# A change to a kernel

A Trainium2 kernel in Tile. Each change is traced through the code before it is run; then its result is given, and at the end why.

## The inputs

From the reference program:

~~~python
D_MODEL = 1024
BATCH = 1
SEQ = 256
DEPTH = 1
ML_HEADS = 4
ML_DQK = 128
ML_DV = 256
CONV_K = 4
RET_HEADS = 4
RET_DQK = 128
RET_DV = 256
ROPE_BASE = 10000.0
CHUNK = 128
N_EXPERTS = 32
TOP_K = 4
D_EXPERT = D_MODEL
SWIGLU_LIMIT = 7.0
SWIGLU_ALPHA = 1.702
EXPERT_BLOCK = 256
EPS = 1e-5
ML_QK_W = ML_HEADS * ML_DQK
ML_V_W = ML_HEADS * ML_DV
RET_QK_W = RET_HEADS * RET_DQK
RET_V_W = RET_HEADS * RET_DV
IN_SIZES = (2 * ML_QK_W, ML_V_W, ML_V_W, 2 * ML_HEADS, RET_QK_W, RET_QK_W, RET_V_W, RET_V_W, D_MODEL, D_MODEL)
D_IN = sum(IN_SIZES)
kernel_name = "hybrid_mlstm_retention_moe_adaln"
_drawn_inputs = setup_inputs
def setup_inputs(seed: int = 0) -> dict:
    key = jax.random.key(seed)
    ks = jax.random.split(key, 24)
    D, L, E, F = D_MODEL, DEPTH, N_EXPERTS, D_EXPERT
    nrm = lambda k, shape, s: jax.random.normal(k, shape, jnp.float32) * s
    x = nrm(ks[0], (BATCH, SEQ, D), 1.0)
    c = nrm(ks[1], (BATCH, D), 1.0)
    offsets = jax.random.randint(ks[2], (BATCH, 1), 0, 1024, dtype=jnp.int32)
    positions = offsets + jnp.arange(SEQ, dtype=jnp.int32)[None, :]
    b_i = -1.0 + nrm(ks[8], (L, ML_HEADS), 0.1)
    b_f = jnp.linspace(3.0, 6.0, ML_HEADS, dtype=jnp.float32)[None, :] + nrm(ks[9], (L, ML_HEADS), 0.1)
    return {
        "x": x,
        "c": c,
        "positions": positions,
        "w_ada": nrm(ks[3], (L, D, 6 * D), 0.5 * D ** -0.5),
        "b_ada": nrm(ks[4], (L, 6 * D), 0.02),
        "norm_mix_g": 1.0 + nrm(ks[5], (L, D), 0.02),
        "w_in": nrm(ks[6], (L, D, D_IN), D ** -0.5),
        "conv_w": nrm(ks[7], (L, CONV_K, 2 * ML_QK_W), CONV_K ** -0.5),
        "conv_b": nrm(ks[10], (L, 2 * ML_QK_W), 0.02),
        "b_if": jnp.concatenate([b_i, b_f], axis=-1),
        "ml_norm_g": 1.0 + nrm(ks[11], (L, ML_V_W), 0.02),
        "ret_norm_g": 1.0 + nrm(ks[12], (L, RET_V_W), 0.02),
        "w_branch_ml": nrm(ks[13], (L, ML_V_W, D), ML_V_W ** -0.5),
        "w_branch_ret": nrm(ks[14], (L, RET_V_W, D), RET_V_W ** -0.5),
        "w_out": nrm(ks[15], (L, D, D), D ** -0.5),
        "norm_ffn_g": 1.0 + nrm(ks[16], (L, D), 0.02),
        "w_router": nrm(ks[17], (L, D, E), D ** -0.5),
        "b_router": nrm(ks[18], (L, E), 0.01),
        "w_gate_up": nrm(ks[19], (L, E, D, 2 * F), D ** -0.5),
        "b_gate_up": nrm(ks[20], (L, E, 2 * F), 0.02),
        "w_down": nrm(ks[21], (L, E, F, D), F ** -0.5),
        "b_down": nrm(ks[22], (L, E, D), 0.02),
        "norm_final_g": 1.0 + nrm(ks[23], (D,), 0.02),
    }
def setup_inputs(seed=0):
    import zlib
    import numpy as np
    out = dict(_drawn_inputs(seed))
    spreads = {}
    factors = {'norm_mix_g': 7.214,
     'conv_b': 64.0,
     'ml_norm_g': 64.0,
     'ret_norm_g': 8.0,
     'norm_ffn_g': 13.699,
     'b_router': 28.898,
     'b_gate_up': 31.96,
     'b_down': 64.0,
     'norm_final_g': 8.572,
     'conv_w': 4.174}
    for name, (base, spread) in spreads.items():
        noise = np.random.default_rng([zlib.crc32(name.encode()), seed]).standard_normal(out[name].shape)
        drawn = base * np.exp(spread * noise) if base else spread * noise
        out[name] = __import__('jax').numpy.asarray(drawn.astype(out[name].dtype))
    for name, factor in factors.items():
        out[name] = (out[name] * factor).astype(out[name].dtype)
    return out
~~~

## The kernel

This version passes the check below. Parts that the changes do not touch are left out, as marked.

~~~python
import math
from contextlib import ExitStack
import numpy as np
import concourse.bass as bass
import concourse.tile as tile
from concourse import mybir
from concourse.bass import ds
from concourse._compat import with_exitstack
F32 = mybir.dt.float32
F32R = mybir.dt.float32r
BF16 = mybir.dt.bfloat16
I32 = mybir.dt.int32
U32 = mybir.dt.uint32
AF = mybir.ActivationFunctionType
OP = mybir.AluOpType
AX = mybir.AxisListType
PSUM = bass.MemoryType.PSUM
D = 1024
T = 256
H = 4
DK = 128
DV = 256
E = 32
K = 4
CAP = 64
EPS = 1e-5
QS = DK ** -0.5
BIG = 3.0e38
ALPHA = 1.702
LIMIT = 7.0
TAIL = ((0, 256), (256, 384), (384, 512))
def const_a(c):
    p = np.arange(128)
    ident = np.eye(128, dtype=np.float32)
    iota = np.broadcast_to(np.arange(1, 65, dtype=np.float32), (128, 64))
    before = (p[:, None] < p[None, :]).astype(np.float32)
    quad = ((p % 32) == 0).astype(np.float32)[:, None]
    thirds = ((p[:, None] % 32 == np.arange(32)[None]) & (p[:, None] < 96)).astype(np.float32)
    return np.ascontiguousarray(np.concatenate([ident, iota, before, quad, c[0].reshape(128, 8), thirds], axis=1))
def const_b():
    s = np.arange(128, dtype=np.float64)
    lg = np.log((1.0 - 2.0 ** (-5.0 - np.arange(H, dtype=np.float32))).astype(np.float64))
    rel = s[None, :] - s[:, None]
    causal = np.where(rel >= 0, 0.0, -1e30)
    decay = np.where(rel[:, None, :] >= 0, np.exp(lg[None, :, None] * np.maximum(rel, 0.0)[:, None, :]), 0.0) * QS
    kdec = np.exp(lg[None, :] * (127.0 - s)[:, None]) * QS
    qdec = np.broadcast_to(np.exp(lg[:, None] * (s + 1.0)[None, :])[None], (128, H, 128))
    inv = np.broadcast_to(10000.0 ** (-np.arange(64) / 64.0), (128, 64))
    parts = [causal, decay.reshape(128, -1), kdec, qdec.reshape(128, -1), inv]
    return np.ascontiguousarray(np.concatenate(parts, axis=1).astype(np.float32))
def rsqrt(nc, dst, v, t):
    nc.scalar.activation(t, v, AF.Sqrt)
    nc.vector.reciprocal(dst, t)
    nc.vector.tensor_mul(t, dst, dst)
    nc.vector.tensor_mul(t, t, v)
    nc.vector.tensor_scalar(t, t, -0.5, 1.5, op0=OP.mult, op1=OP.add)
    nc.vector.tensor_mul(dst, dst, t)
class Weight:
    def __init__(self, tiles, dim=1):
        self.tiles, self.dim = tiles, dim
    def __getitem__(self, at):
        at = list(at) + [slice(None)] * (3 - len(at))
        i = at[self.dim]
        size = (8, 512)[self.dim - 1] // 2
        n, off = divmod(i if isinstance(i, int) else i.start, size)
        at[self.dim] = off if isinstance(i, int) else slice(off, off + i.stop - i.start)
        assert isinstance(i, int) or off + i.stop - i.start <= size
        return self.tiles[n][tuple(at)]
class Pairs:
    def __init__(self, tiles):
        self.tiles = tiles
    def __getitem__(self, at):
        q, k, cs = at
        off = q * 2048 + k % 4 * 512
        return self.tiles[k // 4][:, off + cs.start:off + cs.stop]
class Pieces(Pairs):
    def __getitem__(self, at):
        q, k, cs = at
        width = cs.stop - cs.start
        assert (cs.start, cs.stop) in TAIL
        tile, off = divmod(8 * cs.start, 2048)
        step, row = divmod(k, 512 // width)
        off = (off if tile else 0) * 2 + step * 1024 + q * 512 + row * width
        return self.tiles[tile][:, off:off + width]
@with_exitstack
def block(ctx, tc, I, out, dbg=None):
    nc = tc.nc
    pe, dve, act, pool, sp = nc.tensor, nc.vector, nc.scalar, nc.gpsimd, nc.sync
    dbg = dbg or (lambda name, ap: None)
    cst = ctx.enter_context(tc.tile_pool(name="cst", bufs=1))
    bctx = ExitStack()
    big = bctx.enter_context(tc.tile_pool(name="big", bufs=1))
    def sb(pool_, shape, name, dt=F32, tag=None, bufs=None):
        return pool_.tile(shape, dt, name=name, tag=tag or name, bufs=bufs)
    def f32v(ap):
        return ap.bitcast(F32)
    NAMES = ("W0", "W1", "W2", "W3", "Z", "U3", "U5", "U6", "U1", "U2", "U4")
    ready = {f"W{i}{h}": 0 for i in range(4) for h in "ab"}
    MORE = {"U1": 4, "U2": 8, "U4": 8}
    for name in NAMES:
        for h in "ba":
            size = 2048 + (MORE.get(name, 0) if h == "a" else 0)
            big.tile([128, size], F32, name=f"first{name}{h}", tag=name + h)
    clock = [0]
    def region(tag, shape, name, dt=F32):
        return big.tile(shape, dt, name=name, tag=tag)
    def free(*tags):
        for tag in tags:
            ready[tag] = clock[0] + 0.5
    def place(tags, name, dim=1):
        clock[0] += 1
        for tag in tags:
            if tag in ready:
                ready[tag] = clock[0]
        half = [128, 4, 512] if dim == 1 else [128, 8, 256]
        return Weight([region(tag, half, name + h) for tag, h in zip(tags, "ab")], dim)
    def whole():
        return {n: max(ready[n + "a"], ready[n + "b"]) for n in NAMES if n + "a" in ready and n + "b" in ready}
    def oldest():
        free = whole()
        name = min(free, key=lambda n: (free[n], n))
        return [name + "a", name + "b"]
    def flat(t):
        return t.rearrange("p a b -> p (a b)")
    def wslot(src, name, dim=1):
        w = place(oldest(), name, dim)
        for i, t in enumerate(w.tiles):
            sp.dma_start(flat(t), src(i))
        return w
    LO, HI = slice(0, 4), slice(4, 8)
# ... lines 131 to 153 left out
    BADA, GMIX, GFFN, CW, CB, GML, GRET, GFIN = 0, 48, 56, 64, 96, 104, 112, 120
    def row_of(col8, dst, name, psum):
        for hf in range(2):
            p = psum(f"{name}{hf}")
            for q in range(4):
                k = hf * 4 + q
                pe.transpose(p[:, q * 128:(q + 1) * 128], col8[:, k:k + 1].to_broadcast([128, 128]), ident)
            act.activation(dst[:, hf * 512:(hf + 1) * 512], p, AF.Copy)
    ps = ctx.enter_context(tc.tile_pool(name="ps", bufs=2, space=PSUM))
    mm, tr, at = (lambda name, tag=tag, bufs=bufs: ps.tile([128, 512], F32, name=name, tag=tag, bufs=bufs)
                  for tag, bufs in (("mm", 4), ("tr", 2), ("at", 2)))
    def row_sum(row, z):
        p = tr(f"rs{z}")
        pe.matmul(p, ones, row[:, z * 512:(z + 1) * 512], start=True, stop=True)
        act.activation(row[:, z * 512:(z + 1) * 512], p, AF.Copy)
    def bias(p, e, n, rows=slice(0, CAP), c0=0, c1=512):
        pe.matmul(p[rows, :c1 - c0], id3[:, e:e + 1].to_broadcast([96, CAP]), bex[:, n, c0:c1], start=True, stop=False, skip_group_check=True)
    with ExitStack() as mctx:
        m2 = mctx.enter_context(tc.tile_pool(name="rout", bufs=1))
        m = mctx.enter_context(tc.tile_pool(name="mix", bufs=1))
        parts_h, parts_l = (region("Z" + h, [128, 2048], "parts" + h, F32R) for h in "ab")
        steps_ = {"h": 0, "l": 0}
        def part_of(which, shape):
            i = steps_[which] % 4 * 512
            steps_[which] += 1
            t = (parts_h if which == "h" else parts_l)[:, i:i + 512]
            return t.rearrange("p (a b) -> p a b", a=shape[1])
# ... lines 181 to 183 left out
        def t2(name):
            ring[0] += 1
            i = ring[0] % 3 * 512
            return U6b[:, i:i + 512]
        wada = {}
        def load_ada(j, tag, q):
            if j not in wada:
                wada[j] = place(["U2a", "U1b"] if j == 1 else [tag + "a", tag + "b"], f"wada{j}", 2)
            for i in range(2):
                cs = slice(i * 1024, (i + 1) * 1024)
                sp.dma_start(flat(wada[j].tiles[q])[:, cs], ada(j)(q)[:, cs])
        wfirst = [place([f"W{z}a", f"W{z}b"], f"wfirst{z}") for z in range(3)]
        def load_first(z, s):
            h, cs = s // 2, slice(s % 2 * 1024, (s % 2 + 1) * 1024)
            sp.dma_start(flat(wfirst[z].tiles[h])[:, cs], win(z)(h)[:, cs])
        sp.dma_start(ca, I["const_a"])
        U2b = region("U2b", [128, 1988], "U2b")
        hfs = [U2b[:, i * 256:(i + 1) * 256] for i in range(3)]
        cb = U2b[:, 768:1988]
        rv = cb[:, 0:128]
        sp.dma_start(rv, I["rows"])
        for t in range(2):
            sp.dma_start(x[:, t], I["x"][0, t * 128:(t + 1) * 128])
        SCALE = ((2, "U3", 0), (2, "U3", 1), (3, "W3", 0), (3, "W3", 1))
        SHIFT = ((0, "U4", 0), (0, "U4", 1), (1, "U2a", 0), (1, "U2a", 1))
# ... lines 209 to 216 left out
            if s < 3:
                load_ada(*SHIFT[s + 1])
        clock[0] = 1
        for i, z in enumerate((3, 0, 1, 2)):
            ready.update({f"W{z}a": i, f"W{z}b": i})
        csil = sb(m, [128, 8], "csil")
        crep = cb[:, 128:384].rearrange("p (k r) -> p k r", k=8)
        mod = sb(m, [128, 48], "mod")
        pool.memset(tri[:, 1], 1.0)
        def ada_cols(j, part, rhs, c0=0, n=4):
            p2 = tr(f"adac{j}{c0}")
            for q in range(n):
                pe.matmul(p2[:, q:q + 1], part[:, q * 128:(q + 1) * 128], rhs, start=True, stop=True)
            i = 4 * j + c0
            dve.tensor_add(mod[:, i:i + n], p2[:, :n], cols[:, BADA + i:BADA + i + n])
        def ada_mm(j, tag, q):
            p = tr(f"ada{j}{q}")
            for r in range(2):
                for g in range(4):
                    k = r * 4 + g
                    pe.matmul(p[g * 32:(g + 1) * 32, :256], crep[:, k], wada[j][:, k, q * 256:(q + 1) * 256],
                              start=r == 0, stop=r == 1)
            part = t2(f"part{j}{q}")
            dve.tensor_copy(part[:, :128], p[:, :128])
            act.activation(part[:, 128:256], p[:, 128:256], AF.Copy)
            return lambda: ada_cols(j, part, quad, 2 * q, 2)
        def row_seed(dst, off):
            pool.memset(dst, 0.0)
            sp.dma_start(dst[0:1], I["b_ada"][:, off:off + D])
        def ada_dve(js):
            for j in js:
                w = wslot(ada(j), f"wada{j}")
                row = {4: gm, 5: gm, 10: gf, 11: gf}.get(j)
                if row is not None:
                    part = row[:, (j % 2) * 512:(j % 2 + 1) * 512]
                else:
                    part = U6b[:, 1536:2048]
                for k in range(8):
                    if k or row is not None:
                        dve.scalar_tensor_tensor(part, w[:, k], csil[:, k:k + 1], part, op0=OP.mult, op1=OP.add)
                    else:
                        dve.tensor_scalar(part, w[:, 0], csil[:, 0:1], None, op0=OP.mult)
                    yield
                if row is None:
                    ada_cols(j, part, ones[:, 0:1])
        row_seed(gf, 5 * D)
        later = ada_dve([6, 7, 8, 9, 4, 5, 10, 11])
        def some(n):
            for _ in range(n):
                next(later, None)
        U1a = region("U1a", [128, 2052], "U1a")
        Cs = U1a[:, 0:1028].rearrange("p (h d) -> p h d", h=H)
        EX = U1a[:, 1028:2052]
        nSf = region("U2a", [128, 2056], "nS")
        nS = nSf.rearrange("p (c h d) -> p c h d", c=2, h=H)
        U1b = region("U1b", [128, 1920], "U1b")
        kw = U1b[:, 0:512].rearrange("p (h j) -> p h j", h=H)
        qi = U1b[:, 512:1024].rearrange("p (h j) -> p h j", h=H)
        SR = U1b[:, 1024:1280]
        gc = U1b[:, 1280:1536].rearrange("p (c q) -> p c q", c=2)
        cs_ = U1b[:, 1536:1664].rearrange("p (t i) -> p t i", t=2)
        sn_ = U1b[:, 1664:1920].rearrange("p (t s i) -> p t s i", t=2, s=2)
        U3a = region("U3a", [128, 2048], "U3a")
        U3b = region("U3b", [128, 2048], "U3b")
        U4a = region("U4a", [128, 2056], "U4a")
        vE = U4a.rearrange("p (c h d) -> p c h d", c=2, h=H)
        rvv = region("U4b", [128, 2, D], "rvv")
        hH, hL = (region("U5" + h, [128, 8, T], "h" + h, F32R) for h in "ab")
        def split_high(w, name):
            wh = part_of("h", w.shape)
            act.activation(wh, w, AF.Copy)
            return w, wh, name
        def split_low(w, wh, name):
            wl = part_of("l", w.shape)
            dve.tensor_sub(wl, w, f32v(wh))
            return wh, wl
        def split(w, name):
            return split_low(*split_high(w, name))
        def products1(o, k, part, a, i=0):
            wh, wl = part
            for t in range(2):
                tk = slice(t * 128, (t + 1) * 128)
                pe.matmul(o[t], a[0][:, k, tk], wh[:, i], start=k == 0, stop=False)
                pe.matmul(o[t], a[0][:, k, tk], wl[:, i], start=False, stop=False)
                pe.matmul(o[t], a[1][:, k, tk], wh[:, i], start=False, stop=k == 7)
        def products(o, w, name, a, row=None, cs=slice(0, 512)):
            n = cs.stop - cs.start
            per = 512 // n
            for q in range(0, 8, per):
                wq = w[:, q:q + per, cs]
                if row is not None:
                    dve.tensor_tensor(wq, wq, row.rearrange("p (o n) -> p o n", o=1).to_broadcast([128, per, n]), op=OP.mult)
                part = split(wq, f"{name}q{q}")
                for i in range(per):
                    products1(o, q + i, part, a, i)
        def proj1(src, name, a):
            w = wslot(src, name)
            o = [mm(f"{name}_p{t}") for t in range(2)]
            products(o, w, name, a)
            return o
        def productsT(o, k, part):
            wh, wl = part
            for b in range(4):
                dst = o[b // 2][:, (b % 2) * 256:(b % 2 + 1) * 256]
                cs = slice(b * 128, (b + 1) * 128)
                st = k == 0 and b % 2 == 0
                pe.matmul(dst, wh[:, 0, cs], hH[:, k], start=st, stop=False, skip_group_check=True)
                pe.matmul(dst, wl[:, 0, cs], hH[:, k], start=False, stop=False, skip_group_check=True)
                pe.matmul(dst, wh[:, 0, cs], hL[:, k], start=False, stop=k == 7, skip_group_check=True)
        hh = (hH, hL)
        qT, kT = (U3a[:, z * 1024:(z + 1) * 1024].rearrange("p (h j) -> p h j", h=H) for z in range(2))
        r1 = sb(m, [128, 3, 2], "r1")
        xn = y
        msc = sb(m, [128, 8], "msc")
        xnT = U1a[:, 0:8 * T].rearrange("p (k j) -> p k j", k=8)
        wq0, wq1, wv0 = wfirst
        def scale(s):
            ks = slice(2 * s, 2 * s + 2)
            dve.scalar_tensor_tensor(msc[:, ks], mod[:, 8 + 2 * s:10 + 2 * s], 1.0,
                                     cols[:, GMIX + 2 * s:GMIX + 2 * s + 2], op0=OP.add, op1=OP.mult)
        def modulated(k):
            hf = hfs[k % 3]
            dve.tensor_scalar(hf, xnT[:, k], msc[:, k:k + 1], mod[:, k:k + 1], op0=OP.mult, op1=OP.add)
            act.activation(hH[:, k], xnT[:, k], AF.Identity, bias=mod[:, k:k + 1], scale=msc[:, k:k + 1])
            dve.tensor_sub(hL[:, k], hf, f32v(hH[:, k]))
        pool.memset(vE[:, :, :, DV:DV + 1], 1.0)
        wif = sb(m, [128, 8, 8], "wif")
        sp.dma_start(flat(wif), I["wif"])
        bif = sb(m, [128, 1], "bif")
        for q in range(2):
            sp.dma_start(bif[q * 32:q * 32 + 4], I["b_if"][0, q * 4:q * 4 + 4].rearrange("(a o) -> a o", o=1))
        post = sb(m, [128, 2], "post", I32)
        sp.dma_start(post, I["positions"][0].rearrange("(t p) -> p t", p=128))
        causal = cb[:, 0:128]
        decay = cb[:, 128:640]
        kdec = cb[:, 640:644]
        qdec = cb[:, 644:1156]
        inv = cb[:, 1156:1220]
        wifs = sb(m, [128, 2, 416], "wifs", F32R, tag="gm")
        pool.memset(f32v(wifs), 0.0)
        EX4 = EX.rearrange("p (c h j) -> p c h j", c=2, h=H)
        EX2 = EX.rearrange("p (c hj) -> p c hj", c=2)
        G = nSf[:, 0:6 * T].rearrange("p (i j) -> p i j", i=6)
        rqk = [U3b[:, z * 1024:(z + 1) * 1024].rearrange("p (t h j) -> p t h j", t=2, h=H) for z in range(2)]
        held = {}
        def advance(steps, n=1):
            for _ in range(n if steps else 0):
                next(steps, None)
        def chain_of(*gens):
            for g in gens:
                yield from g
        def both(*gens):
            gens = list(gens)
            while gens:
                gens = [g for g in gens if next(g, 0) is None]
                yield
        def slow(gen):
            for _ in gen:
                yield
                yield
        def conv(z):
            cv = {}
            def taps(b):
                o = oqk[z]
                src = o[b // 2][:, (b % 2) * 256:(b % 2 + 1) * 256]
                return z * 4 + b, src, lambda j: cols[:, CW + j * 8 + z * 4 + b:CW + j * 8 + z * 4 + b + 1]
            for b in range(6):
                if b < 4:
                    c8, src, tap = taps(b)
                    cv[b] = hfs[c8 % 3]
                    act.activation(cv[b], src, AF.Identity, bias=cols[:, CB + c8:CB + c8 + 1], scale=tap(3))
                if b > 1:
                    act.activation((qT, kT)[z][:, b - 2], cv[b - 2], AF.Silu)
                if 0 < b < 5:
                    c8, src, tap = taps(b - 1)
                    for j in range(3):
                        d = 3 - j
                        dve.scalar_tensor_tensor(cv[b - 1][:, d:], src[:, :T - d], tap(j), cv[b - 1][:, d:], op0=OP.mult, op1=OP.add)
                    yield
        def gate_weights():
            step = lambda part, q: wifs[:, part, q * 32:q * 32 + 288].rearrange("p (k c) -> p k c", c=36)[:, :, 0:4]
            for q in range(2):
                s = slice(q * 4, q * 4 + 4)
                act.activation(step(0, q), wif[:, :, s], AF.Copy)
                dve.tensor_sub(step(1, q), wif[:, :, s], f32v(step(0, q)))
        def gate_products():
            fi = held["fi"] = tr("fi")
            for k in range(8):
                wifh, wifl = (wifs[:, i, 36 * k:36 * k + 128] for i in range(2))
                pe.matmul(fi[:, :T], wifh, hH[:, k], start=k == 0, stop=False)
                pe.matmul(fi[:, :T], wifl, hH[:, k], start=False, stop=False)
                pe.matmul(fi[:, :T], wifh, hL[:, k], start=False, stop=k == 7)
        def tables():
            posf = sb(m, [128, 2], "posf")
            dve.tensor_copy(posf, post)
            ang = t2("ang").rearrange("p (i j) -> p i j", i=4)
            for t in range(2):
                dve.tensor_scalar(ang[:, 0, t * 64:(t + 1) * 64], inv, posf[:, t:t + 1], None, op0=OP.mult)
            MAGIC = 12582912.0
            C1 = 6.28125
            C2 = float(np.float32(np.float32((2 * math.pi - C1) * 2 ** 21).astype(np.int32) / 2.0 ** 21))
            C3 = float(np.float32(2 * math.pi - C1 - C2))
            dve.tensor_scalar(ang[:, 1], ang[:, 0], 1.0 / (2 * math.pi), MAGIC, op0=OP.mult, op1=OP.add)
            dve.tensor_scalar(ang[:, 1], ang[:, 1], MAGIC, None, op0=OP.subtract)
            for cc in (C1, C2, C3):
                dve.scalar_tensor_tensor(ang[:, 0], ang[:, 1], -cc, ang[:, 0], op0=OP.mult, op1=OP.add)
            PI = 3.1415925
            dve.tensor_scalar(ang[:, 0], ang[:, 0], PI, -PI, op0=OP.min, op1=OP.max)
            two = lambda ap: ap.rearrange("p (t i) -> p t i", t=2)
            act.activation(sn_[:, :, 1], two(ang[:, 0]), AF.Sin)
            act.activation(ang[:, 2], ang[:, 0], AF.Sin, scale=0.5)
            yield
            dve.tensor_mul(ang[:, 3], ang[:, 2], ang[:, 2])
            dve.tensor_scalar(cs_, two(ang[:, 3]), -2.0, 1.0, op0=OP.mult, op1=OP.add)
            dve.tensor_scalar(sn_[:, :, 0], sn_[:, :, 1], -1.0, None, op0=OP.mult)
        def gates():
            fi = held["fi"]
            fr, hd = slice(32, 36), slice(0, 4)
            f_, u_, w_, l_, c_ = (G[fr, i] for i in range(5))
            on = G[fr, 5]
            pool.memset(on, 1.0)
            pool.memset(SR, 0.0)
            dve.tensor_scalar(f_, fi[fr, :T], bif[fr], None, op0=OP.add)
            dve.scalar_tensor_tensor(u_, f_, -1.0, f_, op0=OP.mult, op1=OP.max)
            act.activation(u_, u_, AF.Exp, scale=-1.0)
            yield
            dve.tensor_scalar(w_, u_, 1.0, None, op0=OP.add)
            act.activation(l_, w_, AF.Ln)
            dve.scalar_tensor_tensor(c_, w_, 1.0, u_, op0=OP.subtract, op1=OP.subtract, reverse1=True)
            dve.reciprocal(w_, w_)
            dve.tensor_mul(c_, c_, w_)
            yield
            dve.tensor_add(l_, l_, c_)
            dve.scalar_tensor_tensor(f_, f_, 0.0, l_, op0=OP.min, op1=OP.subtract)
            acum = U1a[0:4, 0:1024].rearrange("p (i j) -> p i j", i=4)
            a_, g_, M_, mt_ = (acum[:, i] for i in range(4))
            mp = sb(m, [4, 2], "mp")
            for c in range(2):
                cs = slice(c * 128, (c + 1) * 128)
                dve.tensor_tensor_scan(a_[:, cs], on[:, cs], f_[:, cs], initial=0.0, op0=OP.mult, op1=OP.add)
            dve.scalar_tensor_tensor(g_, fi[hd, :T], bif[hd], a_, op0=OP.add, op1=OP.subtract)
            yield
            dve.tensor_tensor_scan(M_[:, :128], g_[:, :128], g_[:, :128], initial=0.0, op0=OP.max, op1=OP.max)
            dve.tensor_add(mp[:, 0:1], a_[:, 127:128], M_[:, 127:128])
            dve.tensor_tensor_scan(M_[:, 128:], g_[:, 128:], g_[:, 128:], initial=mp[:, 0:1], op0=OP.max, op1=OP.max)
            dve.tensor_scalar(mp[:, 1:2], M_[:, 127:128], -1.0, None, op0=OP.mult)
            dve.tensor_add(mt_, a_, M_)
            dve.tensor_copy(SR[0:4], M_)
            dve.tensor_copy(SR[32:36], g_)
            act.activation(SR[64:68], mt_, AF.Exp, scale=-1.0)
            act.activation(SR[96:100, :128], g_[:, :128], AF.Exp, bias=mp[:, 1:2])
            act.activation(SR[96:100, 128:], M_[:, 128:], AF.Exp, bias=mp[:, 0:1], scale=-1.0)
        def gates_to_columns():
            gp = tr("gcp")
            for c in range(2):
                pe.transpose(gp[:, c * 128:(c + 1) * 128], SR[:, c * 128:(c + 1) * 128], ident)
            dve.tensor_copy(gc, gp[:, :256].rearrange("p (c q) -> p c q", c=2))
            yield
        def values(z, o):
            for t in range(2):
                act.activation(vE[:, t, 2 * z:2 * z + 2, :DV], o[t].rearrange("p (h d) -> p h d", h=2), AF.Copy)
        def weights_of_scores():
            for hp in range(2):
                p = at(f"Mb{hp}")
                for q in range(2):
                    h = 2 * hp + q
                    pe.matmul(p[:, q * 256:(q + 1) * 256], ident[:, h:h + 1].to_broadcast([128, 128]), SR,
                              start=True, stop=True)
                held[hp] = p
            yield
            for hp in range(2):
                for q in range(2):
                    h = 2 * hp + q
                    for c in range(2):
                        dve.scalar_tensor_tensor(EX4[:, c, h], held[hp][:, q * 256 + c * 128:q * 256 + (c + 1) * 128],
                                                 gc[:, c, 32 + h:33 + h], causal, op0=OP.subtract, op1=OP.min, reverse0=True)
                yield
            for c in range(2):
                act.activation(EX2[:, c], EX2[:, c], AF.Exp)
            p = tr("kTr")
            for h in range(H):
                pe.transpose(p[:, h * 128:(h + 1) * 128], kT[:, h, :128], ident)
            dve.tensor_tensor(kw, p.rearrange("p (h j) -> p h j", h=H),
                              gc[:, 0, 96:100].rearrange("p (h o) -> p h o", o=1).to_broadcast([128, H, 128]), op=OP.mult)
            yield
            for c in range(2):
                cs = slice(c * 128, (c + 1) * 128)
                p = at(f"S{c}")
                for h in range(H):
                    pe.matmul(p[:, h * 128:(h + 1) * 128], kT[:, h, cs], qT[:, h, cs], start=True, stop=True)
                dve.scalar_tensor_tensor(EX2[:, c], p, QS, EX2[:, c], op0=OP.mult, op1=OP.mult)
                yield
            p = at("qib")
            for h in range(H):
                pe.matmul(p[:, h * 128:(h + 1) * 128], ident[:, 96 + h:97 + h].to_broadcast([128, 128]), SR[:, 128:],
                          start=True, stop=True)
            dve.scalar_tensor_tensor(qi, p.rearrange("p (h j) -> p h j", h=H), QS, qT[:, :, 128:], op0=OP.mult, op1=OP.mult)
        def scores():
            for h in range(H):
                p = at(f"Cs{h}")
                pe.matmul(p[:, :DV + 1], kw[:, h], vE[:, 0, h], start=True, stop=True)
                act.activation(Cs[:, h], p[:, :DV + 1], AF.Copy)
                if h % 2:
                    yield
            for c in range(2):
                for h in range(H):
                    p = at(f"num{c}{h}")
                    pe.matmul(p[:, :DV + 1], EX4[:, c, h], vE[:, c, h], start=True, stop=c == 0)
                    if c:
                        pe.matmul(p[:, :DV + 1], qi[:, h], Cs[:, h], start=False, stop=True)
                    act.activation(nS[:, c, h], p[:, :DV + 1], AF.Copy)
                    if c or h % 2:
                        yield
        def rotated(z):
            for t in range(2):
                o = held[f"rqk{z}"][t]
                tt = t2(f"rt{z}{t}").rearrange("p (h s i) -> p h s i", h=H, s=2)
                ov = o.rearrange("p (h s i) -> p h s i", h=H, s=2)
                dst = rqk[z][:, t].rearrange("p h (s i) -> p (h s) i", s=2)
                dve.tensor_tensor(dst, o.rearrange("p (g i) -> p g i", i=64),
                                  cs_[:, t:t + 1].to_broadcast([128, 8, 64]), op=OP.mult)
                yield
                for s in range(2):
                    dve.tensor_tensor(tt[:, :, s], ov[:, :, 1 - s],
                                      sn_[:, t, s:s + 1].to_broadcast([128, H, 64]), op=OP.mult)
                yield
                dve.tensor_add(dst, dst, tt.rearrange("p h s i -> p (h s) i"))
                yield
        def projections():
            names = ("v1", "rqk0", "rqk1", "rv0")
            parts = {}
            for i in range(32 + 3):
                if i < 32:
                    name, k = names[i // 8], i % 8
                    parts[i] = split(held["w" + name][:, k:k + 1], f"{name}q{k}")
                i -= 3
                if i >= 0:
                    name, k = names[i // 8], i % 8
                    if k == 0:
                        held[name] = [(mm if i > 7 else at)(f"{name}_p{t}") for t in range(2)]
                    products1(held[name], k, parts.pop(i), hh)
                    if i == 7:
                        values(1, held["v1"])
                    yield i
        engines = {e.engine for e in (pe, dve, act)}
        with tc.manual_schedule(engines=engines):
# ... lines 563 to 578 left out
            def turned(k2):
                p = xp[k2] = tr(f"hT{k2}") if k2 > 1 else mm(f"hT{k2}")
                for q in range(2):
                    for t in range(2):
                        k = k2 * 2 + q
                        pe.transpose(p[:, q * 256 + t * 128:q * 256 + (t + 1) * 128], xn[:, t, k * 128:(k + 1) * 128], ident)
            def copied(k2):
                d, p = xnT[:, 2 * k2:2 * k2 + 2], xp[k2].rearrange("p (q j) -> p q j", q=2)
                if k2 % 2:
                    dve.tensor_copy(d, p)
                else:
                    act.activation(d, p, AF.Copy)
            busy = tr("busy")
            for _ in range(16):
                pe.matmul(busy[:, :128], ones, ones, start=True, stop=True)
            col = ada_mm(*SCALE[0])
            turned(0)
            copied(0)
            col()
            scale(0)
            shift = ada_mm(*SHIFT[0])
            p0 = [split(wq0[:, 0:1], "qk0q0")]
            turned(1)
            shift()
            for k in range(2):
                turned(2 + k)
                modulated(k)
                if k == 0:
                    p0.append(split(wq0[:, 1:2], "qk0q1"))
            for k in range(1, 4):
                copied(k)
            oqk = [[mm(f"qk{z}p{t}") for t in range(2)] for z in range(2)]
            ov0 = [at(f"v0_p{t}") for t in range(2)]
            for s in range(4):
                ks = (2 * s, 2 * s + 1)
                p1 = [split(wq1[:, k:k + 1], f"qk1q{k}") for k in ks]
                for k, part in zip(ks, p0):
                    productsT(oqk[0], k, part)
                if s < 3:
                    scol = ada_mm(*SCALE[s + 1])
                else:
                    act.activation(warm, csil[:, 0:1], AF.Silu)
                    gate_weights()
                    side = conv(0)
                p2 = [split(wv0[:, k:k + 1], f"v0q{k}") for k in (ks[:1] if s < 3 else ks)]
                for k, part in zip(ks, p1):
                    productsT(oqk[1], k, part)
                if s == 3:
                    advance(side, 9)
                else:
                    p2.append(split(wv0[:, ks[1]:ks[1] + 1], f"v0q{ks[1]}"))
                    scol()
                    scale(s + 1)
                    shift = ada_mm(*SHIFT[s + 1])
                products1(ov0, ks[0], p2[0], hh)
                if s < 3:
                    p0 = [split(wq0[:, k:k + 1], f"qk0q{k}") for k in (2 * s + 2, 2 * s + 3)]
                    shift()
                    for k in (2 * s + 2, 2 * s + 3):
                        modulated(k)
                products1(ov0, ks[1], p2[1], hh)
        with tc.manual_schedule(engines={pe.engine}):
            held["wv1"] = wslot(win(3), "v1")
            sp.dma_start(cb, I["const_b"])
            for z in range(2):
                held[f"wrqk{z}"] = wslot(win(6 + z), f"rqk{z}")
            held["wrv0"] = wslot(win(8), "rv0")
            gate_products()
            main = projections()
            values(0, ov0)
            side = chain_of(gates(), slow(conv(1)), tables(), gates_to_columns(), weights_of_scores(), scores())
            for i in main:
                if i == 15:
                    side = both(side, rotated(0))
                if i == 23:
                    side = both(side, rotated(1))
                if i > 0:
                    advance(side)
            advance(side, 99)
            dbg("qT", qT)
            dbg("kT", kT)
            dbg("SR", SR)
            dbg("EX", EX4)
            dbg("Cs", Cs)
            dbg("nS", nS)
        gm = sb(m, [128, D], "gm")
        row_seed(gm, 2 * D)
        def layernorm(src, name, den):
            st = sb(m, [128, 8, 6], f"st{name}", tag="st")
            mv = sb(m, [128, 8, 2], f"mv{name}", tag="mv")
            for c in range(2):
                for h in range(H):
                    dve.bn_stats(st[:, c * 4 + h], src[:, c, h, :DV])
                    dve.bn_aggr(mv[:, c * 4 + h], st[:, c * 4 + h])
            sc = sb(m, [128, 8], f"sc{name}", tag="lnsc")
            if den is not None:
                r2 = sb(m, [128, 8], f"r2{name}", tag="lnr2")
                dve.tensor_mul(r2, den, den)
                dve.tensor_mul(r2, r2, mv[:, :, 1])
                dve.tensor_scalar(sc, r2, EPS, None, op0=OP.add)
            else:
                dve.tensor_scalar(sc, mv[:, :, 1], EPS, None, op0=OP.add)
            rs = sb(m, [128, 2, 8], f"rs{name}", tag="lnrs")
            rsqrt(nc, rs[:, 0], sc, rs[:, 1])
            sc = rs[:, 0]
            if den is not None:
                dve.tensor_mul(sc, sc, den)
            for c in range(2):
                for h in range(H):
                    i = c * 4 + h
                    dve.tensor_scalar(src[:, c, h, :DV], src[:, c, h, :DV], mv[:, i, 0:1], sc[:, i:i + 1],
                                      op0=OP.subtract, op1=OP.mult)
        rq, rk = rqk
        dbg("rq", rq)
        dbg("rk", rk)
        den = sb(m, [128, 2, H], "den")
        dv = nS[:, :, :, DV]
        dve.tensor_scalar(den, dv, -1.0, None, op0=OP.mult)
        dve.tensor_tensor(den, den, dv, op=OP.max)
        dve.tensor_tensor(den, den, gc[:, :, 64:68], op=OP.max)
        den = den.rearrange("p c h -> p (c h)")
        dve.reciprocal(den, den)
        layernorm(nS, "m", den)
        brow = sb(m2, [128, E], "brow")
        sp.dma_start(brow, bass.AP(tensor=I["b_router"].tensor, offset=I["b_router"].offset, ap=[[0, 128], [1, E]]))
        wr = sb(m2, [128, 8, E], "wr")
        sp.dma_start(flat(wr), I["wr"])
        braw = [sb(m2, [rows, 512], f"braw{rows}") for rows in (128, 64)]
        sp.dma_start(braw[0], I["bgu"])
        for n in range(2):
            sp.dma_start(braw[1][n * 32:(n + 1) * 32], I["b_down"][0, :, n * 512:(n + 1) * 512])
        def expert_biases():
            dve.tensor_copy(id3, ca[:96, 329:361])
            for j, r in enumerate(braw):
                b3 = sb(m2, [r.shape[0], 3, 512], f"b3{j}", BF16)
                for i in range(3):
                    act.activation(b3[:, i], r, AF.Copy)
                    if i < 2:
                        dve.tensor_sub(r, r, b3[:, i])
                    for n in range(r.shape[0] // 32):
                        act.dma_start(bex[i * 32:(i + 1) * 32, 4 * j + n], b3[n * 32:(n + 1) * 32, i])
# ... lines 720 to 757 left out
        dbg("rS", rS)
        free("U1a", "U1b", "U2b")
        layernorm(rS, "r", None)
        def gated(src, off, func, name):
            for z in range(2):
                o = proj1(win(off + z), f"{name}{z}", hh)
                for t in range(2):
                    s = t2(f"sg{name}{z}{t}")
                    act.activation(s, o[t], func)
                    for q in range(2):
                        d = src[:, t, 2 * z + q, :DV]
                        dve.tensor_mul(d, d, s[:, q * DV:(q + 1) * DV])
                some(6)
# ... lines 771 to 846 left out
        def gate_sum(i):
            if i == 0:
                gsum[:] = [mm(f"gsum{h}") for h in range(2)]
            p = gsum[i // 2][:, i % 2 * 256:(i % 2 + 1) * 256]
            pe.matmul(p, ones, gf[:, i * 256:(i + 1) * 256], start=True, stop=True)
            act.activation(gf[:, i * 256:(i + 1) * 256], p, AF.Copy)
        for z in range(2):
            w = wslot(wb(z), f"wout{z}", dim=1 + z)
            for c0, c1 in ((0, 256), (256, 512)) if z else ((0, 512),):
# ... lines 856 to 860 left out
                if part == 2:
                    loads.enter_context(tc.manual_schedule(engines={sp.engine}))
                    chain.enter_context(tc.manual_schedule(engines={pe.engine}))
                for t in range(2):
# ... lines 865 to 910 left out
        for _ in range(5):
# ... lines 912 to 916 left out
    pairs = ctx.enter_context(tc.tile_pool(name="pairs", bufs=1, reuse_waits="tile"))
    queue = sorted(NAMES, key=lambda n: (whole()[n], n))
    def pair_tile(tag, name):
        return pairs.tile([128, 4096 + MORE.get(tag, 0)], F32, name=name, tag=tag)[:, :4096]
    for name in NAMES:
        pair_tile(name, f"pair{name}")
    def home(name):
        tag = queue.pop(0)
        queue.append(tag)
        return pair_tile(tag, name)
    s = tmp = ctx.enter_context(tc.tile_pool(name="moe", bufs=2, reuse_waits="tile"))
    yacc = None
    def weights():
        ws = sb(s, [128, 2], "ws", bufs=1)
        for t in range(2):
            act.activation(wm[:, t], lg[:, t, :E], AF.Exp, bias=negm[:, t:t + 1])
        dve.tensor_mul(wm, wm, mask)
        dve.tensor_reduce(ws, wm, axis=AX.X, op=OP.add)
        dve.reciprocal(ws, ws)
        dve.tensor_tensor(wm, wm, ws.rearrange("p (t o) -> p t o", o=1).to_broadcast([128, 2, E]), op=OP.mult)
        dbg("wm", wm)
    def blocks():
        p = at("cnt")
        pe.matmul(p[:, :E], tri[:, 1], mask[:, 0], start=True, stop=False)
        pe.matmul(p[:, :E], tri[:, 1], mask[:, 1], start=False, stop=True)
        nbf = sb(s, [1, 2, E], "nbf", bufs=1)
        dve.tensor_scalar(nbf[:, 0], p[0:1, :E], float(CAP), None, op0=OP.is_gt)
        for b in range(2, T // CAP):
            dve.tensor_scalar(nbf[:, 1], p[0:1, :E], float(b * CAP), None, op0=OP.is_gt)
            dve.tensor_add(nbf[:, 0], nbf[:, 0], nbf[:, 1])
        dve.tensor_copy(nb[:, :E], nbf[:, 0])
        dve.tensor_reduce(nbf[:, 1, 0:1], nbf[:, 0], axis=AX.X, op=OP.add)
        dve.tensor_copy(nb[:, E:E + 1], nbf[:, 1, 0:1])
    def gather(pair):
        oh = s.tile([128, 2, 2, CAP], F32, name=f"oh{pair}", tag="oh", bufs=1)
# ... lines 952 to 955 left out
        xg = s.tile([128, 8, 128], F32, name=f"xg{pair}", tag="xg", bufs=1)
# ... lines 957 to 971 left out
    def combiner(pair):
        ow = tmp.tile([128, 2, 2, CAP], F32, name=f"ow{pair}", tag="ow", bufs=1)
# ... lines 974 to 977 left out
        ohT = tmp.tile([128, T], F32R, name=f"ohT{pair}", tag="ohT", bufs=1)
        wsl = tmp.tile([128, 1], F32, name=f"wsl{pair}", tag="wsl", bufs=2)
        def turn():
            p = tr(f"cwp{pair}")
            for t in range(2):
                pe.transpose(p[:, t * 128:(t + 1) * 128], ow[:, t].rearrange("p q s -> p (q s)"), ident)
            dve.tensor_scalar(ohT, p[:, :T], 0.0, None, op0=OP.is_gt)
            dve.tensor_reduce(wsl, p[:, :T], axis=AX.X, op=OP.add)
        return ohT, wsl, turn
    def swiglu(p, a, name, r=128):
        v = p[:r].rearrange("p (z f) -> p z f", z=2)
        g = tmp.tile([128, 256], F32, name=f"g{name}", tag="swg")
        sg = tmp.tile([128, 256], F32, name=f"sg{name}", tag="sws")
        dve.tensor_scalar(g[:r], v[:, 0], LIMIT, None, op0=OP.min)
        act.activation(sg[:r], g[:r], AF.Sigmoid, scale=ALPHA)
        dve.tensor_scalar(a[:r], v[:, 1], LIMIT, -LIMIT, op0=OP.min, op1=OP.max)
        dve.scalar_tensor_tensor(a[:r], a[:r], 1.0, g[:r], op0=OP.add, op1=OP.mult)
        dve.tensor_mul(a[:r], a[:r], sg[:r])
    o = []
    def finish(base, c0, c1, src):
        if c0 == 0:
            o[:] = [s.tile([128, D], F32, name="o0", tag="xg", bufs=1), gno[:, 1]]
# ... lines 1000 to 1019 left out
        for t in range(2):
# ... lines 1021 to 1023 left out
            dve.scalar_tensor_tensor(o[t][:, c0:], x2[:, t, c0:], r, gn[:, c0:], op0=OP.mult, op1=OP.mult)
            (sp, act)[t].dma_start(out[0, t * 128:(t + 1) * 128], o[t])
    FIN = (0, 512, 768, 896)
    NP = E // 2
    def block_of(src, name, step=2048):
        tiles = [home(f"{name}{h}") for h in "ab"]
        for h in range(2):
            for c in range(0, 2048, step):
                cut = lambda ap: ap.rearrange("p (q c) -> p q c", q=2)[:, :, c:c + step] if step < 2048 else ap
                sp.dma_start(cut(tiles[h]), cut(src[h]))
        return Pairs(tiles)
    def gu(pair, n):
        return block_of(I["w1"][pair, n], f"gu{pair}{n}")
    def dn(pair, n):
        return block_of(I["w2"][pair, n], f"dn{pair}{n}", 1024 if pair == NP - 1 else 2048)
    yacc = [[mm(f"ya{t}{n}") for n in range(2)] for t in range(2)]
    waiting = []
    def fill():
        while waiting:
            waiting.pop(0)()
# ... lines 1044 to 1047 left out
    for pair in range(NP):
        last = pair == NP - 1
        def activated(n, p):
            a = tmp.tile([128, 256], F32, name=f"a{pair}{n}", tag="swa")
            swiglu(p, a, f"{pair}{n}")
            def turn(aT):
                p = tr(f"aTp{pair}{n}")
                for q in range(2):
                    pe.transpose(p[:, q * 128:(q + 1) * 128], a[:, q * 128:(q + 1) * 128], ident)
                act.activation(aT[:, 2 * n:2 * n + 2].rearrange("p k s -> p (k s)"), p[:, :256], AF.Copy)
            waiting.append(lambda: turn(aT))
        for n in range(4):
# ... lines 1060 to 1072 left out
            if n == 0:
                aT = tmp.tile([128, 8, 128], F32, name=f"aT{pair}", tag="aT", bufs=1)
# ... lines 1075 to 1084 left out
        for n in range(2):
            cuts = ((0, 512),)
            if last and n:
                cuts = TAIL
                w = Pieces([home(f"tail{h}") for h in "ab"])
                for h in range(2):
                    for c in range(0, 4096, 1024):
                        sp.dma_start(w.tiles[h][:, c:c + 1024], I["tail"][h, :, c:c + 1024])
            else:
                w = dn(pair, n)
            for c0, c1 in cuts:
# ... lines 1096 to 1107 left out
                yp = tmp.tile([128, 512], F32, name=f"yp{pair}{n}{c0}", tag=f"yp{'h' if c0 == 256 else ''}", bufs=1)[:, :c1 - c0]
                dve.scalar_tensor_tensor(yp, p[:, :c1 - c0], wsl, gf[:, cs], op0=OP.mult, op1=OP.mult)
                if last and n:
                    def ended(c0, c1, yp, ohT):
                        y2 = tr(f"y2{c0}").rearrange("p (t c) -> p t c", t=2)
                        for t in range(2):
                            pe.matmul(y2[:, t, :c1 - c0], f32v(ohT[:, t * 128:(t + 1) * 128]), yp, start=True, stop=True)
                        finish(x2, 512 + c0, 512 + c1, [y2[:, t, :c1 - c0] for t in range(2)])
                    waiting.append(lambda c0=c0, c1=c1, yp=yp, ohT=ohT: ended(c0, c1, yp, ohT))
                    continue
                parts = [tmp.tile([128, 512], F32R, name=f"yp{h}{pair}{n}", tag=f"yp{h}", bufs=1) for h in "hl"]
                act.activation(parts[0], yp, AF.Copy)
                dve.tensor_sub(parts[1], yp, f32v(parts[0]))
                def combine(pair, n, ohT, parts):
                    for t in range(2):
                        for i, part in enumerate(parts):
                            pe.matmul(yacc[t][n], ohT[:, t * 128:(t + 1) * 128], part, start=pair == i == 0,
                                      stop=i == 1 and pair >= NP - 2, skip_group_check=True)
# ... lines 1126 to 1137 left out
    with tc.If(more > 0):
        zero = s.tile([128, 128], F32, name="zero", tag="oh", bufs=1)
# ... lines 1140 to 1143 left out
        def beyond(pr, q):
            of = lambda ap: ap.rearrange("p t (r q) -> p t r q", q=2)[:, :, ds(pr, 1), q].rearrange("p t o -> p (t o)")
            one = lambda ap: ap.rearrange("p (r q) -> p r q", q=2)[:, ds(pr, 1), q]
            def load(name, n):
                w = home(f"{name}{n}{q}").rearrange("p (k c) -> p k c", k=8)
                for h in range(2):
                    src = I[{"gux": "w1", "dnx": "w2"}[name]][ds(pr, 1), n, h, :, q * 2048:(q + 1) * 2048]
                    sp.dma_start(flat(w[:, 4 * h:4 * h + 4]), src.rearrange("o p c -> (o p) c"))
                return w
            pcur = s.tile([128, 2], F32, name="pcur", tag="pcur", bufs=1)
            wcur = s.tile([128, 2], F32, name="wcur", tag="wcur", bufs=1)
            sel = s.tile([96, CAP], BF16, name="selx", tag="selx", bufs=1)
# ... lines 1156 to 1159 left out
            with tc.For_i(0, n_e, 1) as b:
                dve.tensor_scalar(pcur, pcur, float(-CAP), None, op0=OP.add)
                oh = s.tile([128, 2, CAP], F32, name="ohx", tag="oh", bufs=1)
                ow = tmp.tile([128, 2, CAP], F32, name="owx", tag="ow", bufs=1)
# ... lines 1164 to 1166 left out
                cwT = tmp.tile([CAP, T], F32, name="cwTx", tag="swa")
# ... lines 1168 to 1171 left out
                xg = s.tile([128, 8, CAP], F32, name="xgx", tag="xg", bufs=1)
# ... lines 1173 to 1180 left out
                aT = tmp.tile([128, 8, CAP], F32, name="aTx", tag="aT", bufs=1)
                for n in range(4):
# ... lines 1183 to 1187 left out
                    a = tmp.tile([128, 256], F32, name=f"ax{n}", tag="swa")
# ... lines 1189 to 1193 left out
                for n in range(2):
# ... lines 1195 to 1200 left out
                    yp = tmp.tile([CAP, 512], F32, name=f"ypx{n}", tag="yp", bufs=1)
# ... lines 1202 to 1211 left out
_INS = ["x", "positions", "b_ada", "b_if", "b_router", "b_down"]
_ROWS = ["b_ada", "norm_mix_g", "norm_ffn_g", "conv_w", "conv_b", "ml_norm_g", "ret_norm_g", "norm_final_g"]
def halves(w, dim=1, rows="kp"):
    *lead, _, cols = w.shape
    w = w.reshape(*lead, *((8, 128) if rows == "kp" else (128, 8)), cols // 512, 512)
    n = len(lead)
    k, p, b, c = (n, n + 1, n + 2, n + 3) if rows == "kp" else (n + 1, n, n + 2, n + 3)
    w = w.transpose(*range(n), b, p, k, c)
    if dim == 1:
        w = w.reshape(*lead, cols // 512, 128, 2, 2048).swapaxes(-2, -3)
    else:
        w = w.reshape(*lead, cols // 512, 128, 8, 2, 256).transpose(*range(n + 1), n + 3, n + 1, n + 2, n + 4)
    return np.ascontiguousarray(w.reshape(*lead, cols // 512, 2, 128, 2048))
def apart(a):
    return a.reshape(*a.shape[:-1], -1, 256, 2).swapaxes(-1, -2).reshape(a.shape)
def arranged(inputs):
    I = {n: np.asarray(a) for n, a in inputs.items()}
    arrays = {n: np.ascontiguousarray(I[n]) for n in _INS}
    arrays["const_a"] = const_a(I["c"])
    arrays["const_b"] = const_b()
    arrays["rows"] = np.concatenate([I[n].reshape(-1, 128) for n in _ROWS])
    win = I["w_in"][0]
# ... lines 1234 to 1258 left out
def kernel(**inputs):
# ... lines 1260 to 1263 left out
    I = {}
    feed = {}
    for n, a in arrays.items():
        feed[f"in_{n}"] = a
        I[n] = nc.dram_tensor(f"in_{n}", a.shape, mybir.dt.from_np(a.dtype), kind="ExternalInput").ap()
    o = nc.dram_tensor("out_0", (1, T, D), F32, kind="ExternalOutput").ap()
# ... lines 1270 to 1274 left out
~~~

## The check

Each version is built for the chip and then run in the instruction-level simulator with its race detector on. The run must end, and the outputs must be finite and agree with the reference within bounds. A version can fail by a data race, a semaphore race, a deadlock, NaN or inf, wrong values, a read of memory that it has not written, or a refusal by the build. The simulator fills memory that was never written with NaN and refuses most reads of bytes that still belong to an earlier tile. Tile gives a tile its slot at its first write; tiles of one tag take their slots in the order in which the code first writes them, while other ready work may be reordered; a deadlock over slots is found when the kernel is built. The race detector takes semaphore waits and drains, with what follows from them, as order. Queue order serves between TensorE's matmuls and transposes, except in the row-tile case below; on another engine it does not order a compute instruction's write after an earlier compute instruction's read, whatever the distance. It also counts as data races, when nothing orders them, two engines on one PSUM bank and 32-partition quadrant, reads included; two matmuls from different row tiles of one tiling mode into one bank and quadrant; and two Pool instructions in which different Q7 cores both read or both write the same 16 partitions, the cores being counted from each operand's start partition. A wait on an engine's compute instruction covers its earlier compute instructions. Most reads of SBUF or PSUM bytes last written under another tensor's name are refused, padding included.

## Change 1, to the kernel above

~~~diff
--- before.py
+++ after.py
@@ -274,8 +274,9 @@
         qi = U1b[:, 512:1024].rearrange("p (h j) -> p h j", h=H)
         SR = U1b[:, 1024:1280]
         gc = U1b[:, 1280:1536].rearrange("p (c q) -> p c q", c=2)
-        cs_ = U1b[:, 1536:1664].rearrange("p (t i) -> p t i", t=2)
-        sn_ = U1b[:, 1664:1920].rearrange("p (t s i) -> p t s i", t=2, s=2)
+        rot = sb(m, [128, 384], "rot")
+        cs_ = rot[:, 0:128].rearrange("p (t i) -> p t i", t=2)
+        sn_ = rot[:, 128:384].rearrange("p (t s i) -> p t s i", t=2, s=2)
         U3a = region("U3a", [128, 2048], "U3a")
         U3b = region("U3b", [128, 2048], "U3b")
         U4a = region("U4a", [128, 2056], "U4a")
@@ -351,7 +352,8 @@
         decay = cb[:, 128:640]
         kdec = cb[:, 640:644]
         qdec = cb[:, 644:1156]
-        inv = cb[:, 1156:1220]
+        inv = sb(m, [128, 64], "inv")
+        sp.dma_start(inv, I["const_b"][:, 1156:1220])
         wifs = sb(m, [128, 2, 416], "wifs", F32R, tag="gm")
         pool.memset(f32v(wifs), 0.0)
         EX4 = EX.rearrange("p (c h j) -> p c h j", c=2, h=H)
@@ -637,6 +639,9 @@
                     for k in (2 * s + 2, 2 * s + 3):
                         modulated(k)
                 products1(ov0, ks[1], p2[1], hh)
+                if s == 1:
+                    for _ in tables():
+                        pass
         with tc.manual_schedule(engines={pe.engine}):
             held["wv1"] = wslot(win(3), "v1")
             sp.dma_start(cb, I["const_b"])
@@ -646,7 +651,7 @@
             gate_products()
             main = projections()
             values(0, ov0)
-            side = chain_of(gates(), slow(conv(1)), tables(), gates_to_columns(), weights_of_scores(), scores())
+            side = chain_of(gates(), slow(conv(1)), gates_to_columns(), weights_of_scores(), scores())
             for i in main:
                 if i == 15:
                     side = both(side, rotated(0))
~~~

### Trace

1. Hunks, in order.
 - Hunk 1: `cs_` and `sn_` leave `U1b[:, 1536:1920]` for a new tile `rot` [128, 384] F32, own tag, pool `m`.
 - Hunk 2: `inv` stops being `cb[:, 1156:1220]`. It becomes a [128, 64] tile in `m`, loaded on SP from `I["const_b"][:, 1156:1220]`.
 - Hunk 3: `tables()` is run to its end at `s == 1`, inside the block that schedules PE, DVE and ACT manually. It touches `posf`, `post`, `inv`, one `t2` slot of `U6b`, and `rot`.
 - Hunk 4: `tables()` leaves the side chain, which loses one yield.

2. Is the column slice of `inv` right? `const_b` concatenates causal 128, decay 4·128 = 512, kdec 4, qdec 512, inv 64. The starts are 0, 128, 640, 644, 1156, and the end is 1220. So 1156:1220 is exactly the 64 frequencies, 256 bytes per row for 128 rows. The source is a DRAM input, the destination is SBUF, both are fp32 and SP issues the copy. It is legal, and it gives the values that the old view held.

3. Why could the old `inv` not be read this early, and does any trace of it remain? `cb = U2b[:, 768:1988]` holds `rv` and `crep` in the first block, and `sp.dma_start(cb, I["const_b"])` comes only in the second. A read at `s == 1` through the old view would have met other data. In the new code `inv` is a tile of its own, written by its own DMA, which precedes the read in program order, so Tile sees a read after write. `cb` is still loaded whole for `causal`, `decay`, `kdec` and `qdec`.

4. The same question for `cs_` and `sn_`. `place(["U2a", "U1b"] if j == 1 ...)` puts `wada[1]` into the U1b slot. SHIFT entries 2 and 3 use j = 1. At `s == 1`, `ada_mm(*SHIFT[2])` reads it, and at `s == 2`, `ada_mm(*SHIFT[3])` reads it again. A table in U1b at `s == 1` would have needed the slot before its last reader. `rot` has a tag that nothing else printed takes, so its first write, the first `Sin`, waits on no release.

5. Coverage of `rot`. `cs_` is columns 0:128 and `dve.tensor_scalar(cs_, ...)` writes all of it. `sn_` is 128:384 as (t, s, i) = 2·2·64 = 256 columns. `act.activation(sn_[:, :, 1], ...)` writes s = 1 and the last `dve.tensor_scalar(sn_[:, :, 0], ...)` writes s = 0. All 384 columns are written under the name `rot`. `rotated` reads `cs_[:, t:t + 1]` and `sn_[:, t, s:s + 1]` from i = 15 on, later in program order. `for _ in tables(): pass` passes the single yield, so nothing after it is lost.

6. Other inputs of `tables()` at `s == 1`. `post` comes from `sp.dma_start(post, ...)`, before the loop. `posf` is a fresh tile written by `dve.tensor_copy(posf, post)`. The functions and the tiles `post`, `inv`, `rot` and `U6b` are all defined ahead of the `with` block. Both loads depend on nothing that comes after them, and SP is not in `engines`. DVE in manual order may stall for them, but neither load waits on DVE.

7. The `U6b` ring. `t2` steps `ring[0]` and takes slot `ring[0] % 3`. Call the slot number of SCALE[0] n. Then SHIFT[0] is n+1, SCALE[1] n+2, SHIFT[1] n+3, SCALE[2] n+4, SHIFT[2] n+5, ang n+6, SCALE[3] n+7, SHIFT[3] n+8. `ang` shares its slot with SHIFT[1]'s part (n+3), whose reader `ada_cols` ran when `shift()` was called at `s == 0`. It is clear of SHIFT[2], read by `shift()` at `s == 1`, before `tables()`. The next user of ang's slot is n+9, `rt00` in `rotated(0)`, after all of `tables()`. Tile records each of these reuses on one tile. Columns 1536:2048 belong to `ada_dve` and the ring stops at 1536.

8. Can the manual order cycle? ACT's `Sin` waits on DVE's clamp, and DVE's `tensor_mul(ang[:, 3], ...)` waits on ACT's second `Sin`. Both come earlier in program order. No PE instruction or PSUM tile is added, so the banks of tr, mm and at are untouched here. The later Silu `warm` and the Identity and Copy activations need functions that may sit in another set. By the Trainium skill's ScalarE page the back end places a load before each activation that needs one. That costs time, not values.

9. Hunk 4, by hand. `advance(side)` runs at i = 1, 2, .... `gates` yields at 1, 2, 3. `slow(conv(1))` has 4·2 = 8 yields, at 4 to 11. At i = 12 the tail of conv (the last Silu) used to run together with the first half of `tables`; now it is followed by `gates_to_columns`. At i = 13 come Mb0 and Mb1, one step earlier than before. Do their `at` slots exist? `v1_p0` and `v1_p1` took both at i = 0, and `values(1, ...)` reads them at i = 7, before. Their SR operand is finished in `gates` by i = 4.

10. The other pools under that shift. rqk0 takes mm at i = 8 from `oqk[0]`, read out by `conv(0)` at s = 3. rqk1 takes mm at i = 16 from `oqk[1]`, whose last taps are emitted by i = 10. rv0 at i = 24 needs rqk0's banks, read by `rotated(0)`, which has 6 yields from i = 15, ending by about i = 21. The `kTr` transpose reads `kT` after conv's end at i = 12. In `tr`, `gcp` follows `fi`, whose last read is in `gates`. Each slot's readers precede its new writer in program order, so PE's fixed order has no backward wait. The final `advance(side, 99)` drains the rest.

11. Waits lost with the removed block: `gates_to_columns` and the scores never read the tables, and `rotated` gets its own wait through `rot`.

12. Space. Growth is 1536 + 256 = 1792 bytes per partition in `m`. The later phase sets `pairs`, with the same 11·16384 + 80 bytes as `big`, beside `moe`. That pool's large printed tags come to 1024 + 4096 + 1024 + 1024 + 3·2048 + 4096 + 3·2048 = 23552 bytes. Of the printed tiles the mixing phase holds `rout` of about 11392 (brow 128, wr 1024, braw 4096, b3 6144) and `mix` of about 4096 for `gm` plus roughly 1.1 KiB of small tiles. That is about 16 KiB against 23 KiB beside the same `cst`, so by the printed tiles at least some 7 KiB stood free. Hidden tiles could lessen it; the exact total cannot be formed.

13. Values. The arithmetic, range reduction and `inv` are unchanged, so the tables are the same numbers. All added operands start at partition 0 and lie in SBUF, and `posf[:, t:t + 1]` is an fp32 [128, 1] scalar.

14. Weighing: no fault was followed to an end. The riskiest new access is the read of `inv` and `post` on DVE at `s == 1`; it is closed by `sp.dma_start(inv, I["const_b"][:, 1156:1220])` standing ahead of it on a dedicated tile. What remains is unseen space. The forecast is that the version passes.

Verdict before the run: it passes the check (chance of passing: 87 in 100).

### Result

The version passed the check. It also gave the right result on a Trainium2 chip.

## Why change 1 passed

A near version deadlocked:

~~~text
DeadlockException: Deadlock detected!
Tile gm_1195 (needed by I-1196, InstMemset from kernel.py::244) is waiting for a slot of tag 'gm' (without tag= or offset=, a tile's tag is its name) of pool 'mix' (bufs=1); all of that tag's slots are held by wifs_189.
Tile U1b_170 (needed by I-807, InstMemset from kernel.py::439) is waiting for a slot of tag 'U1b' (without tag= or offset=, a tile's tag is its name) of pool 'big' (bufs=1); all of that tag's slots are held by wada1b_150.
Tile rqk0b_744 (needed by I-746, InstDMACopy from kernel.py::128) is waiting for a slot of tag 'W0b' of pool 'big' (bufs=1); all of that tag's slots are held by wfirst0b_117.
[cut]
~~~

From that version to this one:

~~~diff
--- before.py
+++ after.py
@@ -275,6 +275,7 @@
         SR = U1b[:, 1024:1280]
         gc = U1b[:, 1280:1536].rearrange("p (c q) -> p c q", c=2)
-        cs_ = U1b[:, 1536:1664].rearrange("p (t i) -> p t i", t=2)
-        sn_ = U1b[:, 1664:1920].rearrange("p (t s i) -> p t s i", t=2, s=2)
+        rot = sb(m, [128, 384], "rot")
+        cs_ = rot[:, 0:128].rearrange("p (t i) -> p t i", t=2)
+        sn_ = rot[:, 128:384].rearrange("p (t s i) -> p t s i", t=2, s=2)
         U3a = region("U3a", [128, 2048], "U3a")
         U3b = region("U3b", [128, 2048], "U3b")
~~~

The danger was where the early tables land. `place(["U2a", "U1b"] if j == 1 ...)` puts half "b" of `wada[1]` in the U1b slot. Its reader is `ada_mm(*SHIFT[3])`, issued at `s == 2`, while `tables()` now runs at the end of `s == 1`.

In the near version `cs_` and `sn_` were views of `U1b`, so the first `Sin` needed that slot. ACT, DVE and PE are in manual order there, so ACT likely could not pass that `Sin` to the work that lets PE reach the `s == 2` reader.

The message fits a stop there. U1b is held by `wada1b_150`; `wfirst0b_117` is unreleased, and its k = 6 and 7 are read by `split` only at `s == 2`; `wifs_189`, which `gate_products` reads later, still holds `gm`. The U1b waiter named is a memset, likely `pool.memset(SR, 0.0)`; the `Sin` is not in the uncut part.

`rot = sb(m, [128, 384], "rot")` gives the tables a tag with no earlier holder. That a slot is taken at first write comes from the check; that its holder keeps it until its readers are done fits the message.

The trace in hindsight. The forecast was right. Step 4 decided it: a table in U1b would need the slot before its last reader, and `rot` has no holder. One detail there is false: "At `s == 1`, `ada_mm(*SHIFT[2])` reads it". SHIFT[2] has q = 0, columns 0:256, which `Weight` sends to tile 0, in U2a; only SHIFT[3], q = 1, at `s == 2` reads U1b.

Step 3's "would have met other data" is unsupported: the printed lines write only `cb` columns 0:384 by then.

Step 8 is wrong that Identity and Copy may sit in another set: the Trainium skill's ScalarE page says that copy and identity appear in every set. Its conclusion, a cost in time and not in values, is not affected.

Step 14 ranks the `inv` and `post` reads as riskiest; the near run puts it at `rot`.

Step 12's space margin rested on left-out tiles; the pass settles that it fits. The counts in steps 7, 9 and 10 recompute.

To carry over. When work is moved earlier into a manually ordered block, find for each tile it writes who still holds that tag's slot, and whether the holder's last reader comes later in that order.
